# A change to a kernel

A Trainium2 kernel in raw Bass for eight cores. Each change is traced through the code before it is run; then its result is given, and at the end why.

## The inputs

From the reference program:

~~~python
D_MODEL = 2048
BATCH = 8
SEQ = 2048
DEPTH = 2
N_A_LAYERS = DEPTH // 2
N_B_LAYERS = DEPTH - N_A_LAYERS
NH_A = 8
DK_A = D_MODEL // 2 // NH_A
DV_A = D_MODEL // NH_A
QK_A = NH_A * DK_A
V_A = NH_A * DV_A
CONV_A = 4
CHUNK = 64
A_IN_COLS = 2 * QK_A + 3 * V_A + 2 * NH_A
NH_B = 16
DH_B = 128
W_B = NH_B * DH_B
QBLOCK = 128
ALPHA = (2.0 * DEPTH) ** 0.25
BETA = (8.0 * DEPTH) ** -0.25
LN_EPS = 1e-5
kernel_name = "yoco_mlstm_stickbreaking_hybrid"
def setup_inputs(seed: int = 0) -> dict:
    key = jax.random.key(seed)
    ks = jax.random.split(key, 16)
    f32 = jnp.float32
    nrm = lambda k, shape: jax.random.normal(k, shape, f32)
    x = nrm(ks[0], (BATCH, SEQ, D_MODEL))
    a_w_in = nrm(ks[1], (N_A_LAYERS, D_MODEL, A_IN_COLS)) * D_MODEL ** -0.5
    i_bias = 0.1 * nrm(ks[2], (N_A_LAYERS, NH_A))
    f_bias = jnp.linspace(3.0, 6.0, NH_A, dtype=f32)[None, :] + 0.1 * nrm(ks[3], (N_A_LAYERS, NH_A))
    a_gate_b = jnp.concatenate([i_bias, f_bias], axis=-1)
    a_conv_w = nrm(ks[4], (N_A_LAYERS, CONV_A, 2 * QK_A)) * CONV_A ** -0.5
    a_conv_b = 0.01 * nrm(ks[5], (N_A_LAYERS, 2 * QK_A))
    a_head_g = 1.0 + 0.02 * nrm(ks[6], (N_A_LAYERS, V_A))
    a_w_out = nrm(ks[7], (N_A_LAYERS, V_A, D_MODEL)) * (V_A ** -0.5) * BETA
    a_ln_g = 1.0 + 0.02 * nrm(ks[8], (N_A_LAYERS, D_MODEL))
    a_ln_b = 0.02 * nrm(ks[9], (N_A_LAYERS, D_MODEL))
    kv_w = nrm(ks[10], (D_MODEL, 2 * W_B)) * D_MODEL ** -0.5
    b_w_in = nrm(ks[11], (N_B_LAYERS, D_MODEL, 2 * W_B)) * D_MODEL ** -0.5
    b_w_out = nrm(ks[12], (N_B_LAYERS, W_B, D_MODEL)) * (W_B ** -0.5) * BETA
    b_ln_g = 1.0 + 0.02 * nrm(ks[13], (N_B_LAYERS, D_MODEL))
    b_ln_b = 0.02 * nrm(ks[14], (N_B_LAYERS, D_MODEL))
    return {"x": x, "a_w_in": a_w_in, "a_gate_b": a_gate_b, "a_conv_w": a_conv_w, "a_conv_b": a_conv_b,
            "a_head_g": a_head_g, "a_w_out": a_w_out, "a_ln_g": a_ln_g, "a_ln_b": a_ln_b,
            "kv_w": kv_w, "b_w_in": b_w_in, "b_w_out": b_w_out, "b_ln_g": b_ln_g, "b_ln_b": b_ln_b}
~~~

## The kernel

This version passes the check below. Parts that the changes do not touch are left out, as marked.

~~~python
import contextlib
import math
import numpy as np
import concourse.bass as bass
import concourse.mybir as mybir
from concourse.bass_utils import run_bass_kernel_spmd
F32 = mybir.dt.float32
BF16 = mybir.dt.bfloat16
AF = mybir.ActivationFunctionType
ALU = mybir.AluOpType
AX = mybir.AxisListType
S = 2048
D = 2048
KC = 16
NT = 16
# ... lines 16 to 22 left out
K = 1024
SCALE = 128.0 ** -0.5
STRETCH = [(0, (0,)), (1, (1, 0)), (2, (2, 1)), (2, (0,)), (3, (3, 2)), (3, (1, 0))]
NST = NH_B * 6 * 4
ATJ = [0, 4, 12, 0, 4, 12]
# ... lines 28 to 42 left out
class Plan:
    def __init__(self):
        self.ev = []
        self.qk = []
# ... lines 47 to 56 left out
        self.gbank, self.vbank, self.slot, self.slotof = [], [], {}, {}
        self.busy, self.ring, self.slots = {}, 0, 19
        self.build()
    def e(self, *a):
        self.ev.append(a)
# ... lines 62 to 64 left out
    def bank(self):
        self.ring += 1
        return (self.ring - 1) % 7
    def qk_block(self, h, w, tb, first=False):
# ... lines 69 to 81 left out
    def flush_silu(self):
        while self.pend:
            j = self.pend.pop(0)
            self.sil.append(j)
            self.e("silu", j)
    def abreast(self, gens):
        for _ in range(4):
            for g in gens:
                next(g)
    def g_tile(self, m, first=False):
        self.gbank.append(self.bank() if first else (1, 7)[m % 2])
        for c in range(0, KC, 4):
# ... lines 94 to 110 stand in the diff
        for m in range(NT, NN):
            if m % NT == 0:
                self.e("hgs", m // NT)
            yield from self.g_tile(m)
            yield from self.v_tile(m)
# ... lines 116 to 180 left out
        for _ in range(2 if X == "B" and t == NT - 1 else 1):
# ... lines 182 to 185 left out
    def ldx(self, X, t):
# ... lines 187 to 190 left out
        for hf in range(2):
            xq = o["xq"] if X == "A" else o["q"]
            slot = f"{X}x{t % 3}{hf}{xq}"
# ... lines 194 to 206 left out
        for _ in range(n):
# ... lines 208 to 266 left out
        for _ in range(n):
# ... lines 268 to 271 left out
    def build(self):
        e = self.e
        self.out = {X: dict(banks=[1, 2, 3, 7] if X == "A" else [4, 5, 6], ev=None, fin=[], defer=False, loaded=-1,
# ... lines 275 to 279 left out
        heads = [(h, w) for h in range(2) for w in range(2)]
        e("ldhg", 0)
        e("ldhg", 1)
# ... lines 283 to 293 stand in the diff
                        pass
                    if x:
# ... lines 296 to 303 stand in the diff
            if tb == 3:
                self.pieces += [("ldqk", h, w, p) for h in (2, 3) for w in range(2) for p in range(2)]
            tiles = range(4 * tb, 4 * tb + 4)
            if tb == 0:
                self.abreast([self.g_tile(m, True) for m in tiles])
                gens = [self.v_tile(m, True) for m in tiles]
                for _ in range(2):
                    for g in gens:
                        next(g)
            else:
# ... lines 314 to 323 stand in the diff
        qks, gvs = self.qk_stream(), self.gv_stream()
        ktr = 0
        woa = {0: (14, 30), 1: (4, 92)}
        for i in range(2):
            e("ktr", i)
        e("sc", 0)
# ... lines 330 to 400 left out
    def cross(self):
# ... lines 402 to 405 left out
        mm = lambda cols: cols / 2400 + 0.0025
        head = sum(cost(n) for n in range(24))
        own = sum(2 * mm(w) for n in range(24) for _, _, w in lane(n)[5])
# ... lines 409 to 489 left out
cst pools constants are written
iv vectors constants are written
u ACT copies of q/k blocks, three each and two in the last token block
# ... lines 493 to 499 stand in the diff
g PE has an o/z tile in its bank
ge ACT has the tanh and silu of an o/z tile
gt DVE has an o/z tile's product
vp PE has a v tile in its bank
ve ACT has a v tile in VX
gm POOL has an o/z tile's product times the head norm's scale
hg POOL has halved the scale of a head's norm
sc PE has a chunk's scores
stm DVE has a chunk's weighted scores
kp ACT has a chunk's weighted keys
num PE has a chunk's numerators
st PE has a chunk's state update
c32 DVE has the new state
cb ACT has the new state in bf16
# ... lines 514 to 516 left out
pj PE has a cross projection block in its bank
# ... lines 518 to 541 left out
        self.eng, self.sem, self.seen = eng, sem, {}
    def wait_ge(self, name, v):
        if v > self.seen.get(name, 0):
            self.seen[name] = v
            self.eng.wait_ge(self.sem(name), v)
def build():
    nc = bass.Bass("TRN2", target_bir_lowering=False)
    dt_in = lambda name, shape: nc.dram_tensor(name, shape, F32, kind="ExternalInput").ap()
    x_in = dt_in("x", [S, D])
    xT_in = dt_in("xT", [4, 128, KC, 512])
    a_qk = dt_in("a_qk", [16, 128, KC, 128])
    a_qk0 = dt_in("a_qk0", [4, 128, 4, 512])
# ... lines 554 to 560 stand in the diff
    a_ln_g = dt_in("a_ln_g", [1, D])
    a_ln_b = dt_in("a_ln_b", [1, D])
    b_wp = dt_in("b_wp", [64, 128, KC, 128])
    b_wo = dt_in("b_wo", [4, 128, KC, 512])
    b_ln_g = dt_in("b_ln_g", [1, D])
    b_ln_b = dt_in("b_ln_b", [1, D])
    y_out = nc.dram_tensor("y", [S, D], F32, kind="ExternalOutput").ap()
    mid_a = nc.dram_tensor("mid_a", [NT, 128, KC, 128], BF16).ap()
    mid_b = nc.dram_tensor("mid_b", [8, 128, KC, 256], BF16).ap()
    plan = Plan()
    with contextlib.ExitStack() as es:
        M = es.enter_context(nc.sbuf_tensor("M", [128, 207 * 512], BF16))
        PS = [es.enter_context(nc.psum_tensor(f"PS{i}", [128, 512], F32)) for i in range(8)]
        sems = {}
        def sem(name):
            if name not in sems:
                sems[name] = es.enter_context(nc.semaphore("s_" + name))
            return sems[name]
# ... lines 579 to 585 left out
        class Bump:
            def __init__(self, lo, hi):
                self.p, self.hi = lo, hi
            def __call__(self, cols, dt=BF16):
                lo = self.p
                self.p += (cols * (2 if dt == BF16 else 4) + 31) // 32 * 32
                assert self.p <= self.hi, (self.p, self.hi)
                return mv(lo, cols, dt)
        def w16(lo, cols):
            return mv(lo, KC * cols).rearrange("p (c n) -> p c n", c=KC)
        al = Bump(205 * K + 640, 207 * K)
# ... lines 597 to 600 left out
        LS = [al(4, F32) for i in range(2)]
# ... lines 602 to 606 left out
        XTv = mv(0, 4 * KC * 512).rearrange("p (b c j) -> p b c j", b=4, c=KC)
        WAG = [w16((64 + 24 * i) * K, 512) for i in range(2)]
        WAV = [w16((80 + 24 * i) * K, 256) for i in range(2)]
        WQK = [w16((112 + 4 * i) * K, 128) for i in range(4)]
        QT = mv(160 * K, 8 * 512).rearrange("p (b j) -> p b j", b=8)
        KT = mv(168 * K, 8 * 512).rearrange("p (b j) -> p b j", b=8)
        al = Bump(176 * K, 205 * K + 640)
        UB = [al(515, F32) for i in range(2)]
        ACC = [al(512, F32) for i in range(2)]
        VX = [al(VW) for i in range(4)] + [mv(160 * K - 1600 * (i + 1), VW) for i in range(15)]
# ... lines 617 to 624 left out
        CB = al(VW)
        STM = [al(128) for i in range(2)]
        KP = [al(128) for i in range(2)]
        WW = al(128, F32)
        FL = al(128, F32)
# ... lines 630 to 641 stand in the diff
        TMP = al(128, F32)
        SMX = al(2, F32)
        ROW = al(512, F32)[0:1, :].rearrange("p (a b) -> p a b", a=4)
# ... lines 645 to 648 left out
        WOA = [w16(lo * K, 512) for lo in (128, 144, 64, 112)]
        MIDL = [w16((80 + 4 * i) * K, 128) for i in range(2)]
        WR = [w16(lo, 128) for lo in (168 * K, 172 * K, 192 * K + 512, 196 * K + 512)]
        kb = lambda x: mv(x * K, 512)
# ... lines 653 to 657 left out
        AT = mv(85 * K, 20 * 512).rearrange("p (j q) -> p j q", j=20)
# ... lines 659 to 661 left out
        al = Bump(200 * K + 512, 205 * K + 640)
# ... lines 663 to 665 left out
        A = [mv((105 + 2 * i) * K, 1024) for i in range(4)] + [al(1024)]
        al = Bump(176 * K, 192 * K + 512)
# ... lines 668 to 696 left out
        def tensor():
            pe, P_ = Engine(nc.tensor, sem), nc.tensor
            held = {}
            def take(bank, kind, x):
                was, y = held.get(bank, (None, 0))
                held[bank] = (kind, x)
                if was == "qk":
                    pe.wait_ge("u", ucum[y + 1])
                elif was == "ca":
                    pe.wait_ge("ca", y)
                elif was == "g":
# ... lines 708 to 713 stand in the diff
                    pe.wait_ge("oa", 6 * y + 5)
                elif was == "st":
                    pe.wait_ge("c32", sts(y))
# ... lines 717 to 727 left out
            def xt_in(tb, c):
                pe.wait_ge(f"d_xt{c // 4 % 2}" if tb == 0 else f"d_xt{c // 8}", 16 * (c // 8 + 1) if tb == 0 else 32 + 16 * tb)
            def qk(j, lo, hi):
                h, w, tb = plan.qk[j]
                s = (2 * h + w) % 4
                bank = plan.qkbank[j]
                if lo == 0:
                    take(bank, "qk", j)
                    if h >= 2:
                        pe.wait_ge(f"d_wqk{s}", 32 * (h // 2))
                for c in range(lo, hi):
                    xt_in(tb, c)
                    if h < 2:
                        pe.wait_ge(f"d_wq0{c // 4 % 2}", 16 * (c // 8 + 1))
                    mm = P_.matmul(PS[bank][:, :], lhsT=WQK[s][:, c, :], rhs=XTv[:, tb, c, :],
# ... lines 743 to 771 stand in the diff
            def g(m, lo, hi):
                h, t = m // NT, m % NT
                bank = plan.gbank[m]
                if lo == 0:
                    take(bank, "g", m)
                    if h:
                        pe.wait_ge(f"d_wag{h % 2}", 128 * ((h + 1) // 2))
                for c in range(lo, hi):
                    if h == 0:
                        pe.wait_ge(f"d_g0{c // 4 % 2}", 16 * (c // 8 + 1))
                    mm = P_.matmul(PS[bank][:, :], lhsT=XTv[:, t // 4, c, (t % 4) * 128:(t % 4 + 1) * 128],
                                   rhs=WAG[h % 2][:, c, :], start=(c == 0), stop=(c == KC - 1))
                if hi == KC:
                    mm.then_inc(sem("g"), 1)
            def v(m, lo, hi):
                h, t = m // NT, m % NT
                bank = plan.vbank[m]
                if lo == 0:
                    take(bank, "v", m)
                    if h:
# ... lines 792 to 800 stand in the diff
                h, t, b, sl, col = blk(n)
                take(0, "sc", n)
                for w in range(2):
                    pe.wait_ge("silu", silord[plan.qkord[h, w, t // 4]] + 1)
                P_.matmul(PS[0][:, 0:128], lhsT=KT[:, b, sl], rhs=QT[:, b, sl], start=True, stop=True).then_inc(sem("sc"), 1)
            def st(n):
# ... lines 807 to 812 left out
                mm = P_.matmul(PS[nb][:, 0:257], lhsT=STM[n % 2], rhs=VX[plan.slot[n]], start=True, stop=(t == 0))
                if t > 0:
                    pe.wait_ge("cb", sts(n - 1))
                    mm = P_.matmul(PS[nb][:, 0:257], lhsT=QT[:, b, sl], rhs=CB, start=False, stop=True)
                mm.then_inc(sem("num"), 1)
                if t < NT - 1:
                    take(6, "st", n)
                    pe.wait_ge("kp", n + 1)
                    P_.matmul(PS[6][:, 0:257], lhsT=KP[n % 2], rhs=VX[plan.slot[n]], start=True, stop=True).then_inc(sem("st"), 1)
            def om(X, q, lo, hi):
                t, nb = q // 4, q % 4
                bank = plan.ombank[X][q]
# ... lines 825 to 832 left out
                for c in range(lo, hi):
# ... lines 834 to 843 left out
                    mm = P_.matmul(PS[bank][:, :], lhsT=lhsT, rhs=rhs, start=(c == 0), stop=(c == KC - 1))
                if hi == KC:
                    mm.then_inc(sem(X + "om"), 1)
            def pj(j, lo, hi):
                h, kind, tb = plan.pj[j]
                u = 4 * h + "KQVZ".index(kind)
                bank = plan.pjbank[j]
# ... lines 851 to 855 left out
                for c in range(lo, hi):
                    mm = P_.matmul(PS[bank][:, :], lhsT=WR[u % 4][:, c, :], rhs=XTv[:, tb, c, :],
                                   start=(c == 0), stop=(c == KC - 1))
                if hi == KC:
                    mm.then_inc(sem("pj"), 1)
            def fz(n):
                h, _, gq, i, diag, parts, w = lane(n)
                pe.wait_ge("pk", kqvs[pjord[h, "Q", gq]])
                for p, (b, lo, wp) in enumerate(parts):
                    f = FZ0[n] + p
                    take(f % 3, "fz", f)
                    pe.wait_ge("pk", kqvs[pjord[h, "K", b]])
                    P_.matmul(PS[f % 3][:, 0:wp], lhsT=QTb[gq][h % 2][:, i * 128:(i + 1) * 128],
                              rhs=KTb[b][h % 2][:, 0:wp], start=True, stop=True).then_inc(sem("zf"), 1)
            def av(g, p):
                h, s, gq, _, diag, parts, _ = lane(4 * g + 3)
                z, b = 4 * h + gq, parts[p][0]
                bank = (3, 7)[z % 2]
                first, own = p == 0 and s != 3 and s != 5, diag and p == len(parts) - 1
                if first:
                    take(bank, "mix", z)
# ... lines 877 to 879 left out
                for j in range(4):
                    f0 = j * 128 if own else 0
                    mm = P_.matmul(PS[bank][:, f0:512], lhsT=VVb[b][h % 2][:, j, :], rhs=AT[:, ATJ[s] + 4 * p + j, f0:512],
# ... lines 883 to 889 stand in the diff
                    own[name](*a)
        def scalar():
            ac, A_ = Engine(nc.scalar, sem), nc.scalar
            def qkx(j):
                h, w, tb = plan.qk[j]
                bank, u, hl = plan.qkbank[j], j % 2, (2 * h + w) % 4
                ac.wait_ge("acc", 4 * (j - 1))
                if tb == 0:
                    ac.wait_ge("iv", 5)
                    A_.copy(out=UB[u][:, 0:3], in_=Z3[:, 0:3]).then_inc(sem("u"), 1)
                else:
                    ac.wait_ge("u", ucum[plan.qkord[h, w, tb - 1] + 1])
                    A_.copy(out=UB[u][:, 0:3], in_=HALO[:, hl, :]).then_inc(sem("u"), 1)
                ac.wait_ge("qk", j + 1)
                A_.copy(out=UB[u][:, 3:515], in_=PS[bank][:, :]).then_inc(sem("u"), 1)
                if tb < 3:
                    ac.wait_ge("u", ucum[j] + 1)
                    A_.copy(out=HALO[:, hl, :], in_=PS[bank][:, 509:512]).then_inc(sem("u"), 1)
            def silu(j):
                h, w, tb = plan.qk[j]
                b = (4 * h + tb) % 8
                ac.wait_ge("acc", 4 * (j + 1))
                if h >= 2:
# ... lines 913 to 926 stand in the diff
                p, x = m % 2, plan.slot[m]
                ac.wait_ge("g", m + 1)
                ac.wait_ge("gt", m - 1)
                ac.wait_ge("oa", 6 * before(m) + 6)
                A_.activation(out=GT[x], in_=PS[plan.gbank[m]][:, 0:256], func=AF.Tanh, scale=0.5)
                A_.activation(out=GZ[p], in_=PS[plan.gbank[m]][:, 256:512], func=AF.Silu).then_inc(sem("ge"), 1)
            def vx(m):
                x, y = plan.slot[m], before(m)
                ac.wait_ge("vp", m + 1)
                if y >= 0 and y % NT < NT - 1:
                    ac.wait_ge("st", sts(y))
                elif y >= 0:
                    ac.wait_ge("num", y + 1)
                A_.copy(out=VX[x][:, 0:256], in_=PS[plan.vbank[m]][:, 0:256]).then_inc(sem("ve"), 1)
            def kp(n):
# ... lines 942 to 944 left out
                ac.wait_ge("ca", 3)
                if n >= 2:
                    ac.wait_ge("st", sts(n - 2))
                A_.activation(out=KP[n % 2], in_=KN[i % 2][:, n % 4, :], func=AF.Copy, scale=WW[:, col:col + 1]).then_inc(sem("kp"), 1)
            def st(n):
                h, t, b, sl, col = blk(n)
                if t < NT - 1:
                    ac.wait_ge("c32", sts(n))
                    ac.wait_ge("num", n + 1)
                    ac.wait_ge("ca", 5)
                    A_.activation(out=CB, in_=C32, func=AF.Copy, scale=DB[:, col + 8:col + 9]).then_inc(sem("cb"), 1)
            def ob(n):
# ... lines 957 to 959 left out
                A_.activation(out=MK[n % 3], in_=HB[p], func=AF.Copy, scale=SS[p][:, 2:3]).then_inc(sem("mk"), 1)
            def norm(X, t):
# ... lines 962 to 965 left out
                for hf in range(2):
                    seg = SCR[X][t % 3][hf]
                    A_.activation(out=seg, in_=seg, func=AF.Identity, bias=LS[p][:, 3:4],
                                  scale=LS[p][:, 1:2]).then_inc(sem(X + "xn"), 1)
            def fin(X, t, hf):
                if X == "A":
                    ac.wait_ge("Afin", 2 * (2 * t + hf) + 2)
                    ac.wait_ge(f"d_x1t{t % 2}", 16 * (t // 2))
                    if t == 0:
                        ac.wait_ge("vp", NN)
                    A_.copy(out=XB[t % 2][:, hf * 1024:(hf + 1) * 1024], in_=SCR[X][t % 3][hf]).then_inc(sem("Axb"), 1)
            def px(j):
                h, kind, tb = plan.pj[j]
                bank = plan.pjbank[j]
# ... lines 980 to 993 left out
                elif kind == "K":
                    ac.wait_ge("zf", 40 * (h - 1))
                    A_.copy(out=KTb[tb][h % 2], in_=PS[bank][:, :]).then_inc(sem("pk"), 1)
                else:
                    ac.wait_ge("zf", 40 * (h - 1) + (4, 12, 24, 0)[tb])
                    A_.copy(out=QTb[tb][h % 2], in_=PS[bank][:, :]).then_inc(sem("pk"), 1)
            def fz(n):
                parts, w = lane(n)[5:]
                for p, (b, lo, wp) in enumerate(parts):
# ... lines 1003 to 1005 left out
                    A_.activation(out=U[n % 2][:, 1024 - w + lo:1024 - w + lo + wp], in_=PS[f % 3][:, 0:wp], func=AF.Sigmoid,
                                  scale=-SCALE).then_inc(sem("us"), 1)
            def car(n):
                s, gq, i = lane(n)[1:4]
                w = lane(n)[6]
                if s in (2, 4):
                    ac.wait_ge("sn", n + 1)
                    A_.copy(out=CAR[gq - 2][:, i:i + 1], in_=P[n % 2][:, 1024 - w:1025 - w]).then_inc(sem("car"), 1)
            def crossinit():
                ac.wait_ge("ci", 3)
            own = dict(qkx=qkx, silu=silu, gate1=gate1, gate5=gate5, gx=gx, vx=vx, kp=kp, st=st, ob=ob, norm=norm,
# ... lines 1017 to 1020 left out
        def vector():
# ... lines 1022 to 1032 left out
            def qkx(j):
                h, w, tb = plan.qk[j]
                u, ch = j % 2, 8 * w + h
                wk = lambda k: PRT[:, k * 16 + ch:k * 16 + ch + 1]
                ve.wait_ge("d_par", 32)
                ve.wait_ge("u", ucum[j + 1])
                if j >= 2:
                    ve.wait_ge("silu", silord[j - 2] + 1)
                V.tensor_scalar(out=ACC[u], in0=UB[u][:, 3:515], scalar1=wk(3), scalar2=PRT[:, 64 + ch:65 + ch],
                                op0=ALU.mult, op1=ALU.add).then_inc(sem("acc"), 1)
                for x, k in enumerate((2, 1, 0)):
# ... lines 1044 to 1062 stand in the diff
            def gate4():
                ve.wait_ge("cp", 4)
                ve.wait_ge("iv", 4)
# ... lines 1066 to 1078 stand in the diff
                ve.wait_ge("ca", 2)
                V.tensor_tensor(out=TMP, in0=AA, in1=PS[7][:, 0:128], op=ALU.subtract).then_inc(sem("cv"), 1)
                V.tensor_tensor(out=BP, in0=BP, in1=PS[7][:, 0:128], op=ALU.subtract).then_inc(sem("cv"), 1)
                ve.wait_ge("ca", 4)
                V.tensor_scalar(out=FL, in0=FL, scalar1=1e18, scalar2=None, op0=ALU.min).then_inc(sem("cv"), 1)
            def gx(m):
                p, x = m % 2, plan.slot[m]
                ve.wait_ge("ge", m + 1)
                V.scalar_tensor_tensor(out=GT[x], in0=GT[x], scalar=1.0, in1=GZ[p],
                                       op0=ALU.add, op1=ALU.mult).then_inc(sem("gt"), 1)
            def sc(n):
                h, t, b, sl, col = blk(n)
                ve.wait_ge("sc", n + 1)
                ve.wait_ge("ca", 3)
# ... lines 1093 to 1095 left out
            def st(n):
# ... lines 1097 to 1099 left out
                ve.wait_ge("st", sts(n))
# ... lines 1101 to 1103 left out
                else:
                    ve.wait_ge("ca", 5)
                    ve.wait_ge("c32", sts(n) - 1)
                    V.scalar_tensor_tensor(out=C32, in0=C32, scalar=DB[:, col:col + 1], in1=PS[6][:, 0:257],
                                           op0=ALU.mult, op1=ALU.add).then_inc(sem("c32"), 1)
            def oa(n):
                h, t, b, sl, col = blk(n)
                p, nb = n % 2, 4 + n % 2
# ... lines 1112 to 1118 stand in the diff
                V.tensor_scalar(out=ss(0), in0=PS[nb][:, 256:257], scalar1=ss(4), scalar2=RT_EPS,
                                op0=ALU.max, op1=ALU.mult).then_inc(sem("oa"), 1)
                V.bn_aggr(out=BMV[p], in_=BST[p]).then_inc(sem("oa"), 1)
# ... lines 1122 to 1124 left out
                V.scalar_tensor_tensor(out=HB[p], in0=PS[nb][:, 0:256], scalar=BMV[p][:, 0:1], in1=GT[plan.slot[n]],
                                       op0=ALU.subtract, op1=ALU.mult).then_inc(sem("oa"), 1)
                V.scalar_tensor_tensor(out=ss(1), in0=ss(0), scalar=ss(0), in1=BMV[p][:, 1:2],
                                       op0=ALU.mult, op1=ALU.add).then_inc(sem("oa"), 1)
            def ev(X, q):
# ... lines 1130 to 1132 left out
                _, slot, v = plan.xld[X][t, nb // 2]
                ve.wait_ge("d_" + slot, v)
                V.scalar_tensor_tensor(out=seg, in0=seg, scalar=ALPHA, in1=PS[plan.ombank[X][q]][:, :],
                                       op0=ALU.mult, op1=ALU.add).then_inc(sem(X + "ev"), 1)
                ve.wait_ge(X + "ev", 2 * q + 1)
                V.bn_stats(out=STATS[t % 2][:, nb * 6:(nb + 1) * 6], in_=seg).then_inc(sem(X + "ev"), 1)
            def norm(X, t):
# ... lines 1140 to 1146 left out
                V.tensor_scalar(out=ls(0), in0=MV[p][:, 1:2], scalar1=LN_EPS, scalar2=None, op0=ALU.add).then_inc(sem(X + "nm"), 1)
            def fin(X, t, hf):
# ... lines 1149 to 1151 left out
                if X == "B" and t == NT - 1:
# ... lines 1153 to 1157 left out
                    for k in range(2):
                        ks, kb = slice(512 * k, 512 * k + 512), slice(hf * 1024 + 512 * k, hf * 1024 + 512 * k + 512)
                        V.scalar_tensor_tensor(out=seg[:, ks], in0=seg[:, ks], scalar=LS[t % 2][:, 1:2], in1=LNB[X][:, kb],
                                               op0=ALU.mult, op1=ALU.add).then_inc(sem("Bfin"), 1)
# ... lines 1162 to 1166 left out
                V.tensor_tensor(out=seg, in0=seg, in1=LNB[X][:, hs], op=ALU.add).then_inc(sem(X + "fin"), 1)
            def crossinit():
                for q in range(NT):
                    for hf in range(2):
                        _, slot, v = plan.yst["A"][q, hf]
                        ve.wait_ge("d_" + slot, v)
# ... lines 1173 to 1206 left out
            def mix(z):
# ... lines 1208 to 1212 left out
                    dst = MID0[:, :, h, :]
                else:
                    dst = MS[z % 3]
# ... lines 1216 to 1222 stand in the diff
                    own[name](*a)
        def load_x(q, X, t):
            for hf in range(2):
                _, slot, v = plan.xld[X][t, hf]
                if t >= 3:
                    _, yslot, yv = plan.yst[X][t - 3, hf]
# ... lines 1229 to 1231 left out
                if X == "B":
# ... lines 1233 to 1238 left out
                    _, yslot, yv = plan.yst["A"][t, hf]
# ... lines 1240 to 1242 left out
                elif t <= 2:
# ... lines 1244 to 1247 left out
                    q.wait_ge("st", sts(NN - 1))
                q.eng.dma_start(out=SCR[X][t % 3][hf], in_=(x_in if X == "A" else y_out)[t * 128:(t + 1) * 128, hf * 1024:(hf + 1) * 1024]).then_inc(sem("d_" + slot), 16)
        def store_y(q, X, t, hf):
            _, slot, v = plan.yst[X][t, hf]
            if X == "B" and t == NT - 1:
                for k in range(2):
                    q.wait_ge("Bfin", 4 * t + 3 * hf + 2 + k)
                    lo = hf * 1024 + 512 * k
                    q.eng.dma_start(out=y_out[t * 128:(t + 1) * 128, lo:lo + 512], in_=SCR[X][t % 3][hf][:, 512 * k:512 * k + 512]).then_inc(sem("d_" + slot), 16)
                return
            q.wait_ge(X + "fin", 2 * (2 * t + hf) + 2)
            if X == "B":
                _, xslot, xv = plan.xld["B"][t, hf]
                q.wait_ge("d_" + xslot, xv)
            q.eng.dma_start(out=y_out[t * 128:(t + 1) * 128, hf * 1024:(hf + 1) * 1024], in_=SCR[X][t % 3][hf]).then_inc(sem("d_" + slot), 16)
        def gpsimd():
            po, G = Engine(nc.gpsimd, sem), nc.gpsimd
            G.memset(ONE32, 1.0).then_inc(sem("cst"), 1)
# ... lines 1266 to 1270 left out
            def ldqk(h, w, p):
                s, c = (2 * h + w) % 4, slice(8 * p, 8 * p + 8)
                po.wait_ge("qk", plan.qkord[h - 2, w, 3] + 1)
                G.dma_start(out=WQK[s][:, c, :], in_=a_qk[8 * w + h][:, c, :]).then_inc(sem(f"d_wqk{s}"), 16)
            def ldxt(tb, x, c, n):
                G.dma_start(out=XTv[:, tb, c:c + n, :], in_=xT_in[tb][:, c:c + n, :]).then_inc(sem(f"d_xt{x % 2}"), 16)
            def ldg(h, p):
                if p < 8:
                    if h >= 2:
                        po.wait_ge("g", NT * (h - 1))
                    c = slice(2 * p, 2 * p + 2)
                    G.dma_start(out=WAG[h % 2][:, c, :], in_=a_g[h][:, c, :]).then_inc(sem(f"d_wag{h % 2}"), 16)
# ... lines 1283 to 1288 stand in the diff
            for c in range(4):
                if c >= 2:
                    po.wait_ge(f"d_xt{c % 2}", 16)
                ldxt(0, c, 4 * c, 4)
# ... lines 1293 to 1299 stand in the diff
                else:
                    po.wait_ge(f"d_g0{c % 2}", 16)
# ... lines 1302 to 1308 stand in the diff
                        po.wait_ge(f"d_v0{x}", 16)
                    else:
                        po.wait_ge(f"d_xt{x}", 16 + 16 * tb)
# ... lines 1312 to 1315 left out
            def hgs(h):
                po.wait_ge(f"d_hg{h % 2}", 16 * (h // 2 + 1))
                G.tensor_scalar(out=HGR[h % 2], in0=HGR[h % 2], scalar1=0.5, scalar2=None, op0=ALU.mult).then_inc(sem("hg"), 1)
            def gx(m):
                h, x = m // NT, plan.slot[m]
                po.wait_ge("gt", m + 1)
                po.wait_ge("hg", h + 1)
                G.tensor_tensor(out=GT[x], in0=GT[x], in1=HGR[h % 2], op=ALU.mult).then_inc(sem("gm"), 1)
            def oa(n):
                p = n % 2
                po.wait_ge("iv", 3)
                po.wait_ge("oa", 6 * n + 6)
# ... lines 1328 to 1336 stand in the diff
                    po.wait_ge("st", sts(n))
                elif nb == 3:
                    po.wait_ge("qk", 64)
# ... lines 1340 to 1342 left out
                G.dma_start(out=WOA[nb][:, c, :], in_=a_wo[nb][:, c, :]).then_inc(sem(f"d_woa{nb}"), 16)
            def norm(X, t):
                p = t % 2
                po.wait_ge(X + "nm", 2 * t + 2)
                G.tensor_tensor(out=LS[p][:, 1:2], in0=LS[p][:, 0:1], in1=NH, op=ALU.pow).then_inc(sem(X + "nrs"), 1)
                po.wait_ge(X + "nrs", 2 * t + 1)
                G.tensor_tensor(out=LS[p][:, 3:4], in0=LS[p][:, 2:3], in1=LS[p][:, 1:2], op=ALU.mult).then_inc(sem(X + "nrs"), 1)
            def ldwr(u, p):
# ... lines 1351 to 1362 left out
                G.dma_start(out=WR[u % 4][:, c, :], in_=b_wp[u][:, c, :]).then_inc(sem(f"d_wr{u % 4}"), 16)
            def gate(z, after):
                po.wait_ge("sg", z + 1)
                po.wait_ge("sb", after)
                G.tensor_tensor(out=SZ[z % NSZ], in0=SZ[z % NSZ], in1=ZC, op=ALU.mult).then_inc(sem("sz"), 1)
            def ldwob(i, p):
                nb, q = i // 4, i % 4
                if i < 11:
                    po.wait_ge("ci", 3)
                    po.wait_ge("Aom", 64)
                    G.dma_start(out=WOB[i][:, p, :], in_=b_wo[nb][:, q * 4 + p, :]).then_inc(sem("d_wob0"), 16)
                else:
                    po.wait_ge("pj", pjord[(NH_B - 1, "Z", 1) if i == 15 else (NH_B - 1, "KQVZ"[i - 11], 3)] + 1)
                    G.dma_start(out=WOB[i][:, p, :], in_=b_wo[nb][:, q * 4 + p, :]).then_inc(sem(f"d_wob{nb}"), 16)
# ... lines 1377 to 1380 left out
            def ldlnb(p):
                po.wait_ge("pj", len(plan.pj))
                hs = slice(1024 * (p % 2), 1024 * (p % 2) + 1024)
                G.dma_start(out=(LNG, LNB)[p // 2]["B"][:, hs], in_=(b_ln_g, b_ln_b)[p // 2][:, hs].partition_broadcast(128)).then_inc(sem("d_Bln"), 16)
# ... lines 1385 to 1409 left out
            own = dict(hgs=hgs, gx=gx, oa=oa, ldg=ldg, ldqk=ldqk, ldwoa=ldwoa, norm=norm, ldwr=ldwr, gate=gate, ldwob=ldwob, preload=preload, ldlnb=ldlnb,
# ... lines 1411 to 1414 left out
        def sync():
            sp, Q = Engine(nc.sync, sem), nc.sync
            Q.dma_start(out=PRT, in_=a_par).then_inc(sem("d_par"), 16)
            Q.dma_start(out=GB, in_=a_gate_b.partition_broadcast(128)).then_inc(sem("d_par"), 16)
# ... lines 1419 to 1469 left out
            own = dict(ldhg=ldhg, ktr=ktr, mt=mt, oc=oc, ldx=ldx, ldln=ldln, fin=fin, xt=xt, vt=vt, sb=sb, store=store)
# ... lines 1471 to 1473 left out
            for X in "AB":
                for t in range(NT):
                    for hf in range(2):
                        _, slot, v = plan.yst[X][t, hf]
                        sp.wait_ge("d_" + slot, v)
# ... lines 1479 to 1489 left out
def _tiles(w, n):
    k, cols = w.shape
    return np.ascontiguousarray(w.reshape(KC, 128, cols // n, n).transpose(2, 1, 0, 3))
def kernel(**inputs):
    f = lambda k: np.asarray(inputs[k], dtype=np.float32)
    x = f("x")
    wi = f("a_w_in")[0]
    og = wi[:, 4096:6144].reshape(D, NH_A, 1, 256)
    zg = wi[:, 6144:8192].reshape(D, NH_A, 1, 256)
    kv = f("kv_w")
    bw = f("b_w_in")[0]
    bp = np.stack([kv[:, 0:2048].reshape(D, NH_B, 128), bw[:, 0:2048].reshape(D, NH_B, 128),
                   kv[:, 2048:4096].reshape(D, NH_B, 128), bw[:, 2048:4096].reshape(D, NH_B, 128)], axis=2)
    cw = f("a_conv_w")[0].reshape(4, 16, 128)
    par = np.concatenate([cw.reshape(64, 128), f("a_conv_b").reshape(16, 128)], axis=0)
    qk = _tiles(wi[:, 0:2048], 128)
    w = {
        "a_qk": qk,
        "a_qk0": np.ascontiguousarray(qk[[0, 8, 1, 9]].reshape(4, 128, 4, 512).transpose(2, 1, 0, 3)),
# ... lines 1509 to 1515 stand in the diff
        "a_ln_g": f("a_ln_g").reshape(1, -1),
        "a_ln_b": f("a_ln_b").reshape(1, -1),
        "b_wp": _tiles(bp.reshape(D, 8192), 128),
        "b_wo": _tiles(f("b_w_out")[0], 512),
# ... lines 1520 to 1524 left out
    for i in range(8):
        xt = np.ascontiguousarray(x[i].reshape(4, 512, KC, 128).transpose(0, 3, 2, 1))
        maps.append(dict(w, x=np.ascontiguousarray(x[i]), xT=xt))
    res = run_bass_kernel_spmd(nc, maps, core_ids=list(range(8)))
    return np.stack([r["y"] for r in res.results], axis=0)
~~~

## The check

Each version is built for the chip and then run in the instruction-level simulator with its race detector on. The run must end, and the outputs must be finite and agree with the reference within bounds. A version can fail by a data race, a semaphore race, a deadlock, NaN or inf, wrong values, a read of memory that it has not written, or a refusal by the build. The simulator fills memory that was never written with NaN and refuses most reads of bytes that still belong to an earlier tile.

## Change 1, to the kernel above

~~~diff
--- before.py
+++ after.py
@@ -94,17 +94,21 @@
             self.e("g", m, c, c + 4)
             if c + 4 < KC:
                 yield None
-        self.slot[m] = x = min(y for y in range(self.slots) if y not in self.busy)
-        self.busy[x] = m
-        self.slotof.setdefault(x, []).append(m)
+        self.take_slot(m)
         self.e("gx", m)
         yield None
+    def take_slot(self, m):
+        if m not in self.slot:
+            self.slot[m] = x = min(y for y in range(self.slots) if y not in self.busy)
+            self.busy[x] = m
+            self.slotof.setdefault(x, []).append(m)
     def v_tile(self, m, first=False):
         self.vbank.append(self.bank() if first else 2)
         for c in range(0, KC, 8):
             self.e("v", m, c, c + 8)
             if c + 8 < KC:
                 yield None
+        self.take_slot(m)
         self.e("vx", m)
         yield None
     def gv_stream(self):
@@ -283,11 +287,12 @@
         for tb in range(4):
             if tb < 2:
                 self.abreast([self.qk_block(h, w, tb, True) for h, w in heads])
-                e("gif", tb)
                 self.flush_silu()
             else:
-                e("gif", tb)
                 if tb == 3:
+                    for m in range(12, 16):
+                        for _ in self.v_tile(m, True):
+                            pass
                     e("gate1")
                 for x, (h, w) in enumerate(heads):
                     for _ in self.qk_block(h, w, tb, True):
@@ -296,8 +301,8 @@
                         was = self.pend.pop(0)
                         self.sil.append(was)
                         e("silu", was)
-                    if tb == 3 and x:
-                        e(("gate2", "gate3", "gate4")[x - 1])
+                    if tb == 3 and x % 2:
+                        e(("gate2", "gate3")[x // 2])
                 self.flush_silu()
             if tb == 0:
                 e("hgs", 0)
@@ -314,10 +319,11 @@
                 for m in tiles:
                     for _ in self.g_tile(m, True):
                         pass
-                    if m == 13:
-                        e("gate5")
-                    for _ in self.v_tile(m, True):
-                        pass
+                    if m in (12, 14):
+                        e(("gate4", "gate5")[m // 2 - 6])
+                    if tb < 3:
+                        for _ in self.v_tile(m, True):
+                            pass
         for _ in range(4):
             self.drip()
         self.pieces += [("ldg", 2, p) for p in range(12)]
@@ -493,7 +499,7 @@
 qk PE has a q/k block in its bank
 acc DVE convolution steps of q/k blocks, four each
 silu ACT has a q/k block in QT or KT
-gif PE has the gate logits of a token block
+gi DVE has a token tile's gate logits
 cv DVE steps of the gate chain
 ca ACT steps of the gate chain
 cp PE steps of the gate chain
@@ -554,7 +560,7 @@
     a_hg = dt_in("a_hg", [1, D])
     a_g = dt_in("a_g", [NH_A, 128, KC, 512])
     a_v = dt_in("a_v", [NH_A, 128, KC, 256])
-    a_gi = dt_in("a_gi", [128, KC, 16])
+    a_v0 = dt_in("a_v0", [128, KC, 272])
     a_par = dt_in("a_par", [128, 80])
     a_gate_b = dt_in("a_gate_b", [1, 16])
     a_wo = dt_in("a_wo", [4, 128, KC, 512])
@@ -630,12 +636,12 @@
         DB = al(128, F32)
         PRT = al(80, F32)
         Z3 = al(4, F32)
-        al = Bump(128 * K, 160 * K - 15 * 1600)
-        WGI = al(KC * 16).rearrange("p (c n) -> p c n", c=KC)
+        V0 = Bump(128 * K, 160 * K - 15 * 1600)(KC * 272).rearrange("p (c n) -> p c n", c=KC)
+        al = Bump(80 * K, 88 * K)
         ID32 = al(128, F32)
         ONE32 = al(128, F32)
         GB = al(16, F32)
-        GI = al(128, F32)
+        GI = al(256, F32).rearrange("p (t g) -> p t g", g=16)
         SPF = al(128, F32)
         BP = al(128, F32)
         AA = al(128, F32)
@@ -708,6 +714,8 @@
                     pe.wait_ge("ge", y + 1)
                 elif was == "v":
                     pe.wait_ge("ve", y + 1)
+                    if y < NT:
+                        pe.wait_ge("gi", y + 1)
                 elif was == "sc":
                     pe.wait_ge("stm", y + 1)
                 elif was == "num":
@@ -743,29 +751,19 @@
                                    start=(c == 0), stop=(c == KC - 1))
                 if hi == KC:
                     mm.then_inc(sem("qk"), 1)
-            def gif(tb):
-                pe.wait_ge("d_wgi", 16)
-                for t in range(4 * tb, 4 * tb + 4):
-                    for c in range(KC):
-                        xt_in(tb, c)
-                        mm = P_.matmul(PS[7][:, t * 16:(t + 1) * 16],
-                                       lhsT=XTv[:, tb, c, (t % 4) * 128:(t % 4 + 1) * 128],
-                                       rhs=WGI[:, c, :], start=(c == 0), stop=(c == KC - 1))
-                mm.then_inc(sem("gif"), 1)
             def gate2():
                 pe.wait_ge("cst", 3)
-                pe.wait_ge("cv", 2)
                 pe.wait_ge("ca", 2)
                 P_.matmul(PS[7][:, 0:128], lhsT=MASKC, rhs=SPF, start=True, stop=True).then_inc(sem("cp"), 1)
             def gate3():
-                pe.wait_ge("cv", 4)
+                pe.wait_ge("cv", 2)
                 P_.matmul(PS[7][0:1, 128:256], lhsT=ONE32[:, 0:1], rhs=SPF, start=True, stop=True).then_inc(sem("cp"), 1)
                 P_.transpose(out=PS[7][:, 256:384], in_=AA, identity=ID32).then_inc(sem("cp"), 1)
             def gate4():
-                pe.wait_ge("cv", 5)
+                pe.wait_ge("cv", 3)
                 P_.matmul(PS[7][0:1, 384:512], lhsT=SMX[:, 0:1], rhs=ID32, start=True, stop=True).then_inc(sem("cp"), 1)
             def gate5():
-                pe.wait_ge("cv", 11)
+                pe.wait_ge("cv", 9)
                 P_.matmul(PS[7][:, 0:128], lhsT=ONE32[0:1, :], rhs=ROW[:, 2, :], start=True, stop=True).then_inc(sem("cp"), 1)
                 P_.matmul(PS[7][:, 128:256], lhsT=ONE32[0:1, :], rhs=ROW[:, 3, :], start=True, stop=True).then_inc(sem("cp"), 1)
                 held[7] = ("ca", 5)
@@ -792,9 +790,10 @@
                         pe.wait_ge(f"d_wav{h % 2}", 64 * ((h + 1) // 2))
                 for c in range(lo, hi):
                     if h == 0:
+                        xt_in(t // 4, c)
                         pe.wait_ge(f"d_v0{c // 8}", 16)
-                    mm = P_.matmul(PS[bank][:, 0:256], lhsT=XTv[:, t // 4, c, (t % 4) * 128:(t % 4 + 1) * 128],
-                                   rhs=WAV[h % 2][:, c, :], start=(c == 0), stop=(c == KC - 1))
+                    mm = P_.matmul(PS[bank][:, 0:256 if h else 272], lhsT=XTv[:, t // 4, c, (t % 4) * 128:(t % 4 + 1) * 128],
+                                   rhs=WAV[h % 2][:, c, :] if h else V0[:, c, :], start=(c == 0), stop=(c == KC - 1))
                 if hi == KC:
                     mm.then_inc(sem("vp"), 1)
             def sc(n):
@@ -883,7 +882,7 @@
                                    start=(first and j == 0), stop=(s in (0, 1, 3, 5) and p == len(parts) - 1 and j == 3),
                                    skip_group_check=True)
                 mm.then_inc(sem("av"), 1)
-            own = dict(qk=qk, gif=gif, gate2=gate2, gate3=gate3, gate4=gate4, gate5=gate5, g=g, v=v, sc=sc,
+            own = dict(qk=qk, gate2=gate2, gate3=gate3, gate4=gate4, gate5=gate5, g=g, v=v, sc=sc,
                        st=st, om=om, pj=pj, fz=fz, av=av)
             for name, *a in plan.ev:
                 if name in own:
@@ -913,14 +912,14 @@
                     ac.wait_ge("num", NT * (h - 2) + 4 * tb + 4)
                 A_.activation(out=(QT, KT)[w][:, b, :], in_=ACC[j % 2], func=AF.Silu).then_inc(sem("silu"), 1)
             def gate1():
-                ac.wait_ge("cv", 1)
-                A_.activation(out=TMP, in_=SPF, func=AF.Exp, scale=-1.0).then_inc(sem("ca"), 1)
+                ac.wait_ge("gi", NT)
+                A_.activation(out=TMP.rearrange("p (t h) -> p t h", h=8), in_=GI[:, :, 8:16], func=AF.Exp, scale=-1.0).then_inc(sem("ca"), 1)
                 ac.wait_ge("ca", 1)
                 A_.activation(out=SPF, in_=TMP, func=AF.Ln, bias=1.0, scale=1.0).then_inc(sem("ca"), 1)
             def gate5():
-                ac.wait_ge("cv", 12)
+                ac.wait_ge("cv", 10)
                 A_.activation(out=WW, in_=TMP, func=AF.Exp, bias=-0.5 * math.log(128.0), scale=1.0).then_inc(sem("ca"), 1)
-                ac.wait_ge("cv", 13)
+                ac.wait_ge("cv", 11)
                 A_.activation(out=FL, in_=BP, func=AF.Exp).then_inc(sem("ca"), 1)
                 A_.activation(out=DB, in_=PS[7][:, 128:256], func=AF.Exp).then_inc(sem("ca"), 1)
             def gx(m):
@@ -1044,19 +1043,17 @@
                     ve.wait_ge("acc", 4 * j + 1 + x)
                     V.scalar_tensor_tensor(out=ACC[u], in0=UB[u][:, k:k + 512], scalar=wk(k), in1=ACC[u],
                                            op0=ALU.mult, op1=ALU.add).then_inc(sem("acc"), 1)
-            def gate1():
-                g3 = PS[7][:, 0:256].rearrange("p (t g) -> p t g", g=16)
-                ve.wait_ge("gif", 4)
-                ve.wait_ge("d_par", 32)
-                V.tensor_tensor(out=SPF.rearrange("p (t h) -> p t h", h=8), in0=g3[:, :, 8:16],
-                                in1=GB[:, 8:16].unsqueeze(1).broadcast_to([128, NT, 8]), op=ALU.add).then_inc(sem("cv"), 1)
-                V.tensor_tensor(out=GI.rearrange("p (t h) -> p t h", h=8), in0=g3[:, :, 0:8],
-                                in1=GB[:, 0:8].unsqueeze(1).broadcast_to([128, NT, 8]), op=ALU.add).then_inc(sem("cv"), 1)
+            def vx(m):
+                if m < NT:
+                    ve.wait_ge("vp", m + 1)
+                    ve.wait_ge("d_par", 32)
+                    V.tensor_tensor(out=GI[:, m, :], in0=PS[plan.vbank[m]][:, 256:272], in1=GB, op=ALU.add).then_inc(sem("gi"), 1)
             def gate2():
                 ve.wait_ge("cp", 1)
                 V.tensor_copy(out=BP, in_=PS[7][:, 0:128]).then_inc(sem("cv"), 1)
-                ve.wait_ge("cv", 3)
-                V.tensor_tensor(out=AA, in0=GI, in1=BP, op=ALU.add).then_inc(sem("cv"), 1)
+                ve.wait_ge("cv", 1)
+                t3 = lambda ap: ap.rearrange("p (t h) -> p t h", h=8)
+                V.tensor_tensor(out=t3(AA), in0=GI[:, :, 0:8], in1=t3(BP), op=ALU.add).then_inc(sem("cv"), 1)
             def gate3():
                 ve.wait_ge("cp", 3)
                 V.tensor_reduce(out=SMX[:, 0:1], in_=PS[7][:, 256:384], axis=AX.X, op=ALU.max).then_inc(sem("cv"), 1)
@@ -1066,13 +1063,13 @@
                 V.tensor_copy(out=hv(SD1)[:, :, 1:17], in_=th(PS[7][0:1, 384:512])).then_inc(sem("cv"), 1)
                 V.tensor_scalar(out=hv(SD0)[:, :, 2:17], in0=th(PS[7][0:1, 128:256])[:, :, 0:15],
                                 scalar1=-1.0, scalar2=None, op0=ALU.mult).then_inc(sem("cv"), 1)
-                ve.wait_ge("cv", 7)
+                ve.wait_ge("cv", 5)
                 V.tensor_tensor_scan(out=SR2, data0=SD0, data1=SD1, initial=0.0, op0=ALU.add, op1=ALU.max).then_inc(sem("cv"), 1)
-                ve.wait_ge("cv", 8)
+                ve.wait_ge("cv", 6)
                 V.tensor_copy(out=th(ROW[:, 2, :]), in_=hv(SR2)[:, :, 1:17]).then_inc(sem("cv"), 1)
                 V.tensor_tensor(out=th(ROW[:, 3, :]), in0=hv(SR2)[:, :, 0:16], in1=hv(SD0)[:, :, 1:17],
                                 op=ALU.add).then_inc(sem("cv"), 1)
-                ve.wait_ge("cv", 10)
+                ve.wait_ge("cv", 8)
                 V.tensor_tensor(out=ROW[:, 3, :], in0=ROW[:, 3, :], in1=ROW[:, 2, :], op=ALU.subtract).then_inc(sem("cv"), 1)
             def gate5():
                 ve.wait_ge("cp", 6)
@@ -1112,7 +1109,7 @@
                 ss = lambda i: SS[p][:, i:i + 1]
                 ve.wait_ge("num", n + 1)
                 V.bn_stats(out=BST[p], in_=PS[nb][:, 0:256]).then_inc(sem("oa"), 1)
-                ve.wait_ge("cv", 14)
+                ve.wait_ge("cv", 12)
                 V.tensor_scalar(out=ss(4), in0=PS[nb][:, 256:257], scalar1=-1.0, scalar2=FL[:, col:col + 1],
                                 op0=ALU.mult, op1=ALU.max).then_inc(sem("oa"), 1)
                 ve.wait_ge("oa", 6 * n + 2)
@@ -1216,7 +1213,7 @@
                     ve.wait_ge(f"d_ms{z % 3}", 16 * ms_before(z))
                 two = (lambda ap: ap.rearrange("p (b n) -> p b n", b=2)) if z == 60 else (lambda ap: ap)
                 V.tensor_tensor(out=dst, in0=two(PS[(3, 7)[z % 2]][:, :]), in1=two(SZ[z % NSZ][:, :]), op=ALU.mult).then_inc(sem("mx"), 1)
-            own = dict(qkx=qkx, gate1=gate1, gate2=gate2, gate3=gate3, gate4=gate4, gate5=gate5, gx=gx, sc=sc, st=st,
+            own = dict(qkx=qkx, vx=vx, gate2=gate2, gate3=gate3, gate4=gate4, gate5=gate5, gx=gx, sc=sc, st=st,
                        oa=oa, ev=ev, norm=norm, fin=fin, crossinit=crossinit, sn=sn, sb=sb, mix=mix)
             for name, *a in plan.ev:
                 if name in own:
@@ -1283,6 +1280,10 @@
                 else:
                     if h >= 2:
                         po.wait_ge("vp", NT * (h - 1))
+                    if h == 2:
+                        po.wait_ge("cv", 12)
+                        po.wait_ge("ca", 5)
+                        po.wait_ge("cp", 6)
                     c = slice(4 * p - 32, 4 * p - 28)
                     G.dma_start(out=WAV[h % 2][:, c, :], in_=a_v[h][:, c, :]).then_inc(sem(f"d_wav{h % 2}"), 16)
             WQ0 = mv(112 * K, 4 * KC * 128).rearrange("p (s n) -> p s n", s=4)
@@ -1293,7 +1294,6 @@
                 if c >= 2:
                     po.wait_ge(f"d_wq0{c % 2}", 16)
                 G.dma_start(out=WQ0[:, :, 512 * c:512 * (c + 1)], in_=a_qk0[c]).then_inc(sem(f"d_wq0{c % 2}"), 16)
-            G.dma_start(out=WGI, in_=a_gi).then_inc(sem("d_wgi"), 16)
             for c in range(4):
                 if c < 2:
                     po.wait_ge(f"d_xt{c}", 32)
@@ -1302,7 +1302,7 @@
                 G.dma_start(out=WAG[0][:, 4 * c:4 * c + 4, :], in_=a_g[0][:, 4 * c:4 * c + 4, :]).then_inc(sem(f"d_g0{c % 2}"), 16)
             for c in range(2):
                 po.wait_ge(f"d_g0{c}", 32)
-                G.dma_start(out=WAV[0][:, 8 * c:8 * c + 8, :], in_=a_v[0][:, 8 * c:8 * c + 8, :]).then_inc(sem(f"d_v0{c}"), 16)
+                G.dma_start(out=V0[:, 8 * c:8 * c + 8, :], in_=a_v0[:, 8 * c:8 * c + 8, :]).then_inc(sem(f"d_v0{c}"), 16)
             for tb in range(1, 4):
                 for x in range(2):
                     if tb == 1:
@@ -1328,9 +1328,7 @@
                 G.tensor_tensor(out=SS[p][:, 2:3], in0=SS[p][:, 1:2], in1=NH, op=ALU.pow).then_inc(sem("rs"), 1)
             def ldwoa(nb, n, p):
                 if nb == 0:
-                    po.wait_ge("cv", 14)
-                    po.wait_ge("ca", 5)
-                    po.wait_ge("cp", 6)
+                    po.wait_ge("vp", NT)
                 if nb < 2:
                     po.wait_ge("oa", 6 * n + 6)
                     po.wait_ge("num", n + 1)
@@ -1509,7 +1507,7 @@
         "a_hg": f("a_head_g").reshape(1, -1),
         "a_g": _tiles(np.concatenate([og, zg], axis=2).reshape(D, 4096), 512),
         "a_v": _tiles(wi[:, 2048:4096], 256),
-        "a_gi": _tiles(wi[:, 8192:8208], 16)[0],
+        "a_v0": _tiles(np.concatenate([wi[:, 2048:2304], wi[:, 8192:8208]], axis=1), 272)[0],
         "a_par": np.ascontiguousarray(par.T),
         "a_gate_b": f("a_gate_b").reshape(1, -1),
         "a_wo": _tiles(f("a_w_out")[0], 512),
~~~

### Trace

1. The hunks, in order:
- `take_slot` is split out and called from `g_tile` and `v_tile`.
- `gif` events go. At tb 3 the v tiles 12..15 come before `gate1`, and gate2/gate3 follow blocks x=1 and x=3.
- gate4/gate5 follow g tiles 12 and 14.
- Semaphore `gif` becomes `gi`. Input `a_gi` becomes `a_v0`, 272 columns.
- `V0` sits at 128K, the gate scratch moves to 80K..88K, and `GI` is 256 columns.
- `take` adds a `gi` wait. PE gates are renumbered.
- `v` of head 0 writes 272 columns.
- ACT `gate1` reads `GI`. DVE gains `vx` and loses `gate1`.
- cv numbers drop by 2.
- Pool `ldg` gains waits at h == 2. The V0 load replaces WGI and WAV[0]. `ldwoa` waits on `vp`.
- The host packs `a_v0`.

2. Slots. For tb 0..2, `g_tile` takes the slot first and the call in `v_tile` finds `m in self.slot`. At tb 3, `v_tile(12)` takes the lowest free slot, then 13, 14 and 15. The later `g_tile` calls find them taken. Nineteen slots hold sixteen tiles, so the `min` is never empty in the prologue. `vbank` and `gbank` are still appended in m order, so `plan.vbank[12]` is tile 12's bank.

3. Space at 128K. V0 is 16*272*2 = 8704 bytes, from 131072 to 139776. The limit is 163840 - 24000 = 139840, which is also where the lowest VX slot starts. It fits with 64 bytes spare.

4. Space at 80K, limit 8192 bytes. The printed tiles are ID32 512, ONE32 512, GB 64, GI 1024, SPF 512, BP 512, AA 512, TMP 512, SMX 32 and ROW 2048. The sum is 6240. Lines 645 to 648 are left out; they should hold SD0, SD1 and SR2. `hv(...)[:, :, 1:17]` gives 8*17 fp32, or 544 bytes each: 1632 in all. The total is then 7872, under 8192 by 320. A further full 128-column fp32 tile there would overflow, but the printed lines name none; MASKC's declaration is not printed.

5. Who else owns 80K..88K? It is WAV[0] first, and later `MIDL` among others. Head 0 now reads `V0[:, c, :]`, and head 1 reads WAV[1] at 104K. The first write to WAV[0] is therefore `ldg(2, p>=8)`. Could it overwrite live scratch? It waits for `cv` 12, `ca` 5 and `cp` 6. Recounting cv: gate2 gives 1, 2; gate3 gives 3; gate4 gives 4 to 9; gate5 gives 10 to 12. For cp: gate2 1, gate3 2 and 3, gate4 4, gate5 5 and 6. For ca: gate1 1 and 2, gate5 3, 4, 5. All final values are covered, so the last readers of BP, TMP, ROW and ID32 have ended.

6. Do the intermediate numbers fit? gate3 on PE waits `cv` 2, so DVE's bank 7 read (1) and AA (2) are done. gate4 waits 3, the reduce into SMX. The scan waits 5, after the two fills of SD1 and SD0. The ROW copy waits 6, the scan. The subtraction waits 8, both ROW writes. gate5 on PE waits 9, the subtraction. ACT waits 10 for TMP and 11 for BP. FL's reader waits 12. Every number names its producer.

7. Removed PE wait `cv` 2 in gate2: it guarded bank 7 against DVE reading the gate logits. `bank()` returns 0..6, and g tiles from 16 use `(1, 7)`, so bank 7 is unused before gate2. SPF now comes from ACT and `ca` 2 orders it. The removed waits hide nothing.

8. GI. DVE `vx(m)` for m < 16 waits `vp` m+1 and `d_par` 32, then writes GI[:, m, :] as PSUM columns 256:272 plus GB. One PSUM input and one SBUF input are legal. ACT gate1 waits `gi` 16 and reads columns 8:16. DVE gate2 reads columns 0:8 after `cp` 1, which follows `ca` 2 and so `gi` 16. The host puts the eight i columns first and the f columns second, matching `a_gate_b`. Shapes 128x16x8 agree with the `t3` view.

9. V0 landing. Pool loads chunks 0..7 under d_v00 and 8..15 under d_v01, and PE waits `d_v0{c // 8}` 16. `xt_in(t // 4, c)` now precedes each head 0 matmul. At tb 3, c = 0 it waits d_xt0 >= 80: that is 32 from tb 0 plus 16 for each of three blocks. The early v tiles therefore do not read an unloaded XT. The 272 fp32 outputs take 1088 bytes, inside one bank.

10. Deadlock at tb 3? PE runs v 12..15. Their banks were held by earlier qk, g or v work whose ACT and DVE events come earlier in the plan. ACT then does vx 12..15 and waits `gi` 16, and DVE reaches vx(15) with nothing of gate1 in front. PE issues two qk blocks before waiting for `ca` 2. The third and fourth blocks precede gate3. `(...)[m // 2 - 6]` gives 0 for m = 12 and 1 for 14, and tiles of tb 1 and 2 never match. Pool's `ldg(2)` is queued after the whole gate chain, so no cycle shows.

11. Reuse of a v bank. `take` waits `ve` y+1 and, for y < 16, `gi` y+1. Both readers are covered before PE rewrites it. The pair of readers is another matter: ACT reads `PS[plan.vbank[m]][:, 0:256]` and DVE reads `[:, 256:272]`, each released by `vp` m+1 alone. Nothing orders one against the other. The Trainium skill's PSUM page says that ScalarE and VectorE reads of one bank and quadrant at the same time raise `PSUM_COLLISION` on silicon and mostly return wrong data. Neither access is a write, so no byte depends on their order. The check runs in the simulator, and whether it counts two reads as a bank conflict is not settled by the printed lines.

12. `ldwoa` nb == 0 writes 128K..144K. V0 is read only by head 0's v matmuls, and `vp` 16 ends them. The VX slots above are still guarded by the `oa` and `num` waits. The moved scratch no longer lies there, so dropping cv, ca and cp is sound.

13. Weighing. Counts, spaces, landings and bank reuse all close. The riskiest new access is DVE's read of columns 256:272 beside ACT's read of the same bank. As a data dependence it is closed by `vp` before and by `pe.wait_ge("gi", y + 1)` after. As a chip bank rule it remains open, a possible rather than certain fault under this check. The forecast is a pass, with a bank conflict as the main alternative.

Verdict before the run: it passes the check (chance of passing: 66 in 100).

### Result

The version failed with a data race.

~~~text
PsumBankConflict: PSUM bank conflict (core 0): DVE READ(PS1) and the earlier Activation READ(PS1) both use PSUM bank 1, partitions 0-31, and nothing orders them: the earlier instruction is Activation instruction #25 and engine DVE is only synchronized with Activation instructions through #24.
Prior Instruction I-10635 : ACT TensorCopy out=[dt.bfloat16@M_set+94240:[[105984, 128], [1, 256]]] in=[dt.float32@PS1_set:[[512, 128], [1, 256]]]  update:S[s_ve]++1
Current Instruction I-3899 : DVE TensorTensor out=[dt.float32@M_set+20752:[[52992, 128], [1, 16]]] in=[dt.float32@PS1_set+256:[[512, 128], [1, 16]], dt.float32@M_set+20736:[[52992, 128], [1, 16]]] op=AluOpType.add  update:S[s_gi]++1
~~~

## Trying a fix

Step 11 found this: the Activation read updating `s_ve` and the DVE read updating `s_gi` share PS1, with DVE synchronized only through Activation #24, not #25. The output offset 20752 names `GI[:, 0, :]`, tile 0. DVE must wait for ACT's `ve` count m + 1.

~~~diff
--- before.py
+++ after.py
@@ -1047,4 +1047,5 @@
                 if m < NT:
                     ve.wait_ge("vp", m + 1)
+                    ve.wait_ge("ve", m + 1)
                     ve.wait_ge("d_par", 32)
                     V.tensor_tensor(out=GI[:, m, :], in0=PS[plan.vbank[m]][:, 256:272], in1=GB, op=ALU.add).then_inc(sem("gi"), 1)
~~~

`ve` rises once per tile in plan order, so m + 1 names ACT's copy of the same bank, for all sixteen tiles. ACT's `vx(m)` waits only on earlier work and never on `gi` m + 1, so no cycle appears. `take` still holds PE for both readers, and gate5's bank 7 reads are ordered by `cv` 11. What remains is a fault in the moved scratch or renumbered gates that this conflict hid. Chance of passing: 87 in 100.

The patched version passed the check.

The run confirms that the added `ve` wait removes the conflict and that no second fault surfaces in the moved scratch or the renumbered gates; the patched version was not run on a chip. The patch cures the fault. DVE can no longer read a head 0 v tile before ACT has copied it, or while ACT copies it; only the second of these is what the bank does not allow, and either order of the two reads would have served. The kept `vp` wait is redundant, because ACT waits for it before raising `ve`.

## Why change 1 failed

The deciding rule is the one on the Trainium skill's PSUM page: two engines may not access one bank and quadrant at once, reads against reads and disjoint columns included. The check enforces it for reads. Before change 1 the gate logits sat in bank 7 and DVE read them there, while ACT alone read the v bank.

A chip would be harmed if the reads overlap, with status 1004 and mostly wrong data.

The trace in hindsight. Step 11 found the exact pair, then went wrong. It said "Neither access is a write, so no byte depends on their order", which contradicts the page cited one sentence earlier: colliding readers mostly get wrong data. It then left open whether the simulator "counts two reads as a bank conflict", though the check names nothing that would exempt reads, and the page lists ScalarE read with VectorE read among the measured collisions.

The printed lines were enough: `ac.wait_ge("vp", m + 1)` and `ve.wait_ge("vp", m + 1)` on one bank, with the semaphore `ve` absent from the waits of DVE's new `vx`. Step 13 repeated the error by calling the fault only possible and forecasting a pass. Missing order is a static fact; only the overlap in time depends on the schedule.

Step 11's first half holds: PE's reuse of the bank is guarded by both semaphores, and the patched version relies on that unchanged. The space sum of step 3 and the gate counts of steps 5 and 6 also hold. The total of step 4 rests on left-out lines, though the build, in which `Bump` asserts its limit, accepted the space.

To carry over. When a change packs extra columns into a PSUM bank and gives them to a second engine, look for a wait between the two readers, since waiting for the same matmul does not order ScalarE against VectorE on one bank and quadrant.
